# A change to a kernel

A Trainium2 kernel in raw Bass. Each change is traced through the code before it is run; then its result is given, and at the end why.

## The inputs

From the reference program:

~~~python
D_MODEL = 1024
BATCH = 1
SEQ = 1024
DEPTH = 1
N_MIXERS = 2
N_LAYERS_A = (DEPTH + N_MIXERS - 1) // N_MIXERS
N_LAYERS_B = DEPTH // N_MIXERS
N_META = 16
D_RNN = D_MODEL
N_LRU_BLOCKS = 4
LRU_BLOCK = D_RNN // N_LRU_BLOCKS
CONV_WIDTH = 4
LRU_C = 8.0
HEAD_DIM = 64
N_Q_HEADS = D_MODEL // HEAD_DIM
N_KV_HEADS = 4
Q_PER_KV = N_Q_HEADS // N_KV_HEADS
WINDOW = 128
QKV_WIDTH = (N_Q_HEADS + 2 * N_KV_HEADS) * HEAD_DIM
N_BUCKETS = 32
MAX_EXACT = N_BUCKETS // 2
MAX_DISTANCE = WINDOW
N_EXPERTS = 64
TOP_K = 8
N_GROUPS = 8
TOPK_GROUPS = 4
D_EXPERT = 256
D_SHARED = 256
ROUTED_SCALE = 2.5
EXPERT_BLOCK = 256
ALPHA = (2 * DEPTH) ** 0.25
BETA = (8 * DEPTH) ** -0.25
LN_EPS = 1e-5
kernel_name = "hybrid_rglru_swa_sink_moe_deepnorm"
_drawn_inputs = setup_inputs
def setup_inputs(seed: int = 0) -> dict:
    key = jax.random.key(seed)
    ks = jax.random.split(key, 24)
    f32 = jnp.float32
    nrm = lambda k, s, sc: jax.random.normal(k, s, f32) * sc
    u = jax.random.uniform(ks[8], (N_LAYERS_A, D_RNN), f32, minval=0.9, maxval=0.999)
    s8 = u ** (1.0 / LRU_C)
    a_param = jnp.log(s8) - jnp.log1p(-s8)
    return {
        "x": nrm(ks[0], (BATCH, SEQ, D_MODEL), 1.0),
        "meta_tokens": nrm(ks[1], (N_META, D_MODEL), 1.0),
        "rg_w_in": nrm(ks[2], (N_LAYERS_A, D_MODEL, 2 * D_RNN), D_MODEL ** -0.5),
        "rg_b_in": nrm(ks[3], (N_LAYERS_A, 2 * D_RNN), 0.01),
        "rg_conv_w": nrm(ks[4], (N_LAYERS_A, CONV_WIDTH, D_RNN), CONV_WIDTH ** -0.5),
        "rg_conv_b": nrm(ks[5], (N_LAYERS_A, D_RNN), 0.01),
        "rg_w_gates": nrm(ks[6], (N_LAYERS_A, N_LRU_BLOCKS, LRU_BLOCK, 2 * LRU_BLOCK), LRU_BLOCK ** -0.5),
        "rg_b_gates": nrm(ks[7], (N_LAYERS_A, N_LRU_BLOCKS, 2 * LRU_BLOCK), 0.01),
        "rg_a_param": a_param,
        "rg_w_out": nrm(ks[9], (N_LAYERS_A, D_RNN, D_MODEL), D_RNN ** -0.5 * BETA),
        "attn_w_qkv": nrm(ks[10], (N_LAYERS_B, D_MODEL, QKV_WIDTH), D_MODEL ** -0.5),
        "attn_sinks": nrm(ks[11], (N_LAYERS_B, N_Q_HEADS), 1.0),
        "attn_w_o": nrm(ks[12], (N_LAYERS_B, N_Q_HEADS * HEAD_DIM, D_MODEL), (N_Q_HEADS * HEAD_DIM) ** -0.5 * BETA),
        "rel_bias_table": nrm(ks[13], (N_BUCKETS, N_Q_HEADS), 0.5),
        "ln_gain": 1.0 + nrm(ks[14], (DEPTH, 2, D_MODEL), 0.02),
        "ln_bias": nrm(ks[15], (DEPTH, 2, D_MODEL), 0.02),
        "router_w": nrm(ks[16], (DEPTH, D_MODEL, N_EXPERTS), D_MODEL ** -0.5),
        "router_bias": nrm(ks[17], (DEPTH, N_EXPERTS), 0.01),
        "expert_w_gu": nrm(ks[18], (DEPTH, N_EXPERTS, D_MODEL, 2 * D_EXPERT), D_MODEL ** -0.5),
        "expert_w_down": nrm(ks[19], (DEPTH, N_EXPERTS, D_EXPERT, D_MODEL), D_EXPERT ** -0.5 * BETA),
        "shared_w_gu": nrm(ks[20], (DEPTH, D_MODEL, 2 * D_SHARED), D_MODEL ** -0.5),
        "shared_w_down": nrm(ks[21], (DEPTH, D_SHARED, D_MODEL), D_SHARED ** -0.5 * BETA),
    }
def setup_inputs(seed=0):
    import zlib
    import numpy as np
    out = dict(_drawn_inputs(seed))
    spreads = {}
    factors = {'rg_b_gates': 16.76}
    for name, (base, spread) in spreads.items():
        noise = np.random.default_rng([zlib.crc32(name.encode()), seed]).standard_normal(out[name].shape)
        drawn = base * np.exp(spread * noise) if base else spread * noise
        out[name] = __import__('jax').numpy.asarray(drawn.astype(out[name].dtype))
    for name, factor in factors.items():
        out[name] = (out[name] * factor).astype(out[name].dtype)
    return out
~~~

## The kernel

This version passes the check below. Parts that the changes do not touch are left out, as marked.

~~~python
import math
import concourse.bass as bass
import numpy as np
from concourse import mybir
from concourse.alu_op_type import AluOpType as ALU
ACT = mybir.ActivationFunctionType
AX = mybir.AxisListType.X
F32 = mybir.dt.float32
F32R = mybir.dt.float32r
BF16 = mybir.dt.bfloat16
I32 = mybir.dt.int32
U32 = mybir.dt.uint32
P = 128
D = 1024
KT = D // P
N_META = 16
SEQ = 1024
L = N_META + SEQ
CHUNK = 348
LP = 3 * CHUNK
TILES = -(-L // P)
ROWS = [min(P, L - i * P) for i in range(TILES)]
LRU_BLOCKS = 4
LB = D // LRU_BLOCKS
# ... lines 25 to 27 left out
E = 64
# ... lines 29 to 32 left out
F = 256
FT = F // P
# ... lines 35 to 38 left out
BLOCK = 164
REST = BLOCK - P
NB_MAX = -(-L // BLOCK)
STRIDE = NB_MAX * BLOCK
LIST_COLS = -(-((E + 1) * STRIDE + 2 * BLOCK) // P)
LIST = LIST_COLS * P
T_MAX = E + (L * TOP_K) // BLOCK + 1
WINDOW = 256
assert WINDOW >= BLOCK and WINDOW & (WINDOW - 1) == 0
ROW_TILES = -(-(L + WINDOW) // P)
ALL_ROWS = ROW_TILES * P
# ... lines 50 to 55 stand in the diff
class SbufMap:
    def __init__(self, nc):
        self.nc = nc
        self.base = -(-nc.sbuf_base // 64) * 64
    def at(self, name, offset, shape, dtype):
        return self.nc.alloc_sbuf_tensor_at(name, list(shape), dtype, offset=self.base + offset)
class Chain:
    def __init__(self, eng, sem):
        self.eng, self.sem, self.n = eng, sem, 0
# ... lines 65 to 72 left out
def build(nc, hT, h_rows, w_in, chan, w_gates, w_out, ln, router_w, router_b, w_gu, w_down,
          sh_gu, sh_down, out):
    m = SbufMap(nc)
    sem = lambda name: nc.alloc_semaphore(name)
    bank = nc.alloc_psum_tensor("bank", [P, 8, 512], F32)
    h1_rows = nc.dram_tensor("h1_rows", (ALL_ROWS, D), F32).ap()
    expert_list = nc.dram_tensor("expert_list", (LIST, 2), I32).ap()
    routed_rows = nc.dram_tensor("routed_rows", (ALL_ROWS, D), F32).ap()
# ... lines 81 to 103 left out
    entries = [m.at(f"entries{j}", 203328 + 32 * j, [P, 2, 2], I32) for j in range(2)]
    to_row = [m.at(f"to_row{j}", 203392 + 32 * j, [P, 2], I32) for j in range(2)]
    weight = [m.at(f"weight{j}", 203456 + 32 * j, [P, 2], F32) for j in range(2)]
    blank = m.at("blank", 183136, [P, D], F32)
# ... lines 108 to 127 left out
    wout_raw = m.at("wout_raw", 0, [P, KT, D], F32)
    wout_lo = m.at("wout_lo", 0, [P, KT, D], F32R)
    wout_hi = m.at("wout_hi", 33408, [P, KT, D], F32R)
    z_hi = [m.at(f"z_hi{j}", 66816 + 4096 * j, [P, KT, P], F32R) for j in range(2)]
    z_lo = [m.at(f"z_lo{j}", 75008 + 4096 * j, [P, KT, P], F32R) for j in range(2)]
    h_in = m.at("h_in", 83200, [P, D], F32)
    hot = m.at("hot", 87296, [P, TOP_K, E], F32)
    picked = m.at("picked", 89344, [P, TOP_K, E], F32)
    ln_b = m.at("ln_b", 91392, [P, 2, D], F32)
# ... lines 137 to 139 left out
    top_of = m.at("top_of", 66176, [P, GROUPS, 8], F32)
    rowval = m.at("rowval", 66432, [P, E], F32)
    small = m.at("small", 211648, [P, 10, 8], F32)
    idx_u = m.at("idx_u", 211968, [P, 2, 8], U32)
    ghot = m.at("ghot", 212032, [P, TOP_GROUPS, GROUPS], F32)
# ... lines 145 to 164 stand in the diff
    up_lo = m.at("up_lo", 29824, [P, STEPS, BLOCK], F32)
# ... lines 166 to 174 stand in the diff
    blank_ready, routed_cleared = sem("blank_ready"), sem("routed_cleared")
    y_stored = [sem(f"y_stored{j}") for j in range(2)]
    par_loaded = sem("par_loaded")
    hT_loaded = [sem(f"hT_loaded{k}") for k in range(KT)]
    hT_hi_ready, hT_lo_ready = sem("hT_hi_ready"), sem("hT_lo_ready")
# ... lines 180 to 198 left out
    def in_col(n, j):
        return (D if j < LT else 0) + n * LB + (j % LT) * P
    N_IN = 2 * LT * LRU_BLOCKS
    PER = 4 * LT
    with nc.Block() as block:
        @block.sync
        def _(sp):
# ... lines 206 to 229 left out
            sp.dma_start(expert_list.rearrange("(p c) w -> p c w", p=P), pads[:, :, :]
                         ).then_inc(list_cleared, 16)
            sp.dma_start(routed_rows.rearrange("(p r) d -> p r d", p=P),
                         blank[:, :].unsqueeze(1).to_broadcast([P, ROW_TILES, D])
# ... lines 234 to 242 left out
        def _(pool):
# ... lines 244 to 264 left out
            for b in range(2):
                s.step(pool.memset(entries[b][:, :, :], 0))
            pool.wait_ge(blank_ready, 1)
            pool.dma_start(h1_rows[L:, :].rearrange("(p r) d -> p r d", p=ROWS[-1]),
                           blank[0:ROWS[-1], :].unsqueeze(1).to_broadcast(
                               [ROWS[-1], (ALL_ROWS - L) // ROWS[-1], D])).then_inc(y_stored[1], 16)
# ... lines 271 to 291 left out
        def _(pe):
            for n in range(LRU_BLOCKS):
                for j in range(PER):
# ... lines 295 to 310 left out
                    for k in range(kt):
# ... lines 312 to 314 left out
                        for c in range(3):
                            last = split_product(
                                pe, bank[:, b0 + c, 0:CHUNK],
                                [a[:, k, c0:c0 + P] for a in w],
                                [a[:, k, c * CHUNK:(c + 1) * CHUNK] for a in x],
# ... lines 320 to 322 left out
        def _(act):
            rows3 = lambda a: a.rearrange("p (c t) -> p c t", c=3)
            def psum_tile(s):
                act.wait_ge(tile_done, s + 1)
                b0 = 3 * (s % 2)
                return bank[:, b0:b0 + 3, 0:CHUNK]
# ... lines 329 to 403 left out
        def _(dve):
# ... lines 405 to 421 left out
            s.step(dve.tensor_tensor(r, e, r, ALU.mult))
            s.step(dve.tensor_tensor(q2, r, r, ALU.mult))
            s.step(dve.tensor_scalar(v, q2, 1.0 / 19, 1.0 / 17, ALU.mult, ALU.add))
            for d in (15, 13, 11, 9, 7, 5, 3, 1):
                s.step(dve.tensor_tensor(v, v, q2, ALU.mult))
                s.step(dve.tensor_scalar(v, v, 1.0 / d, None, ALU.add))
            s.step(dve.scalar_tensor_tensor(v, v, 2.0, r, ALU.mult, ALU.mult))
            s.step(dve.tensor_scalar(r, a, -1.0, 0.0, ALU.mult, ALU.max))
            s.step(dve.tensor_tensor(v, v, r, ALU.add))
            s.step(dve.tensor_scalar(lru_coef[:, 0, :], v, -LRU_C, None, ALU.mult))
            dve.tensor_scalar(lru_coef[:, 1, :], v, LRU_C, None, ALU.mult).then_inc(coef_ready, 1)
            for n in range(LRU_BLOCKS):
                for c in range(LT):
# ... lines 435 to 437 left out
                    s.step(dve.tensor_scalar(xc[:, c, :], xr[:, c, 0:LP], cw(0),
                                             par[:, C_CB + ch:C_CB + ch + 1], ALU.mult, ALU.add))
                    for k in range(1, CONV):
                        s.step(dve.scalar_tensor_tensor(xc[:, c, :], xr[:, c, k:k + LP], cw(k),
                                                        xc[:, c, :], ALU.mult, ALU.add))
# ... lines 443 to 446 left out
                for c in range(LT):
                    dve.wait_ge(th_ready, LT * n + c + 1)
                    s.step(dve.tensor_tensor(gate_a[:, c, :], decay[:, c, :], decay[:, c, :],
                                             ALU.mult))
                    dve.scalar_tensor_tensor(th[:, c, :], gate_a[:, c, :], 1.0, th[:, c, :],
                                             ALU.add, ALU.mult).then_inc(mult2_ready, 1)
                for c in range(LT):
                    s.step(dve.tensor_tensor(gate_x[:, c, :], xc[:, c, :], gate_x[:, c, :],
                                             ALU.mult))
                    dve.wait_ge(mult_ready, LT * n + c + 1)
                    s.step(dve.tensor_tensor(gate_x[:, c, :], gate_x[:, c, :], th[:, c, :],
                                             ALU.mult))
                    s.step(dve.tensor_tensor_scan(xc[:, c, :], decay[:, c, :], gate_x[:, c, :],
                                                  0.0, ALU.mult, ALU.add))
                    ch = n * LT + c
                    dve.tensor_tensor(zT[:, ch, :], zT[:, ch, :], xc[:, c, :], ALU.mult
# ... lines 463 to 465 left out
    h_loaded, h_used = sem("h_loaded"), sem("h_used")
    z_hi_ready, z_lo_ready = sem("z_hi_ready"), sem("z_lo_ready")
    z_clear = sem("z_clear")
    mix_ready, var_ready, std_ready = sem("mix_ready"), sem("var_ready"), sem("std_ready")
# ... lines 470 to 473 left out
    h1_stored = sem("h1_stored")
    place_ready, listed = sem("place_ready"), sem("listed")
    pool_steps = pool_n[0]
    cols = lambda i: slice(i * P, i * P + ROWS[i])
    sh_loaded = sem("sh_loaded")
# ... lines 479 to 481 left out
    sh_up, sh_act, sh_ready = sem("sh_up"), sem("sh_act"), sem("sh_ready")
    hid_clear = sem("hid_clear")
    x_turned, up_done, down_done = sem("x_turned"), sem("up_done"), sem("down_done")
    entries_free = sem("entries_free")
    xT_moved, hid_ready, hid_step = sem("xT_moved"), sem("hid_ready"), sem("hid_step")
    y_act, y_dve, ysb_free = sem("y_act"), sem("y_dve"), sem("ysb_free")
    rows3 = lambda a: a.rearrange("p (c t) -> p c t", c=3)
    wgu_loaded = [sem(f"wgu_loaded{j}") for j in range(2)]
    wd_loaded = [sem(f"wd_loaded{j}") for j in range(2)]
# ... lines 491 to 496 stand in the diff
    PARTS = 4
    part_k = lambda part: slice(part * KT // PARTS, (part + 1) * KT // PARTS)
    sp_pass, pool_pass = sem("sp_pass"), sem("pool_pass")
    def blocks_to_run(eng):
        return eng.value_load(sched_row[0:1, 2:3], min_val=E, max_val=T_MAX + 1)
    def of_block(eng, t, what, top):
        return eng.value_load(sched_row[0:1, bass.ds(t * 4 + what, 1)], min_val=0, max_val=top)
    with nc.Block() as block:
        @block.sync
        def _(sp):
            sp.dma_start(ln_b[:, :, :], ln[0:2, :].unsqueeze(0).to_broadcast([P, 2, D])
                         ).then_inc(b_loaded, 16)
            sp.dma_start(rw[:, :, :], router_w.rearrange("(k p) e -> p k e", p=P)
# ... lines 510 to 515 stand in the diff
                if i >= 1:
# ... lines 517 to 525 stand in the diff
            sp.wait_ge(sched_ready, 3)
            sp.dma_start(sched_dram, sched_i[:, :]).then_inc(sched_stored, 16)
            sp.wait_ge(sched_stored, 16)
            sp.dma_start(sched_row[:, :], sched_dram.rearrange("(o b) c -> o (b c)", o=1)
                         ).then_inc(sched_loaded, 16)
# ... lines 531 to 546 stand in the diff
                    sp.dma_start(wgu_raw[b][:, :, :],
                                 w_gu[bass.ds(e, 1)].rearrange("o (k p) c -> p (o k) c", p=P)
                                 ).then_inc(wgu_loaded[b], 16)
                    sp.wait_ge(down_done, t * STEPS + STEPS)
                    sp.sem_inc(sp_pass, 1)
# ... lines 552 to 557 stand in the diff
            s.n = pool_steps
            pool.memset(h1T[:, :, L:LP], 0.0).then_inc(z_clear, 1)
            pool.wait_ge(list_cleared, 16)
            def enlist(i):
                r = ROWS[i]
                pool.wait_ge(place_ready, i + 1)
                for j in range(TOP_K):
                    pool.indirect_dma_start(
                        out=expert_list,
                        out_offset=bass.IndirectOffsetOnAxis(ap=place[0:r, i, j:j + 1], axis=0),
                        in_=entry[0:r, i, j, :], in_offset=None).then_inc(listed, 16)
            for i, r in enumerate(ROWS):
# ... lines 570 to 572 left out
                s.step(pool.tensor_tensor(h1[0:r, i, :], h1[0:r, i, :], ln_b[0:r, 0, :], ALU.mult))
                pool.tensor_tensor(h1[0:r, i, :], h1[0:r, i, :], ln_b[0:r, 1, :], ALU.add
# ... lines 575 to 577 left out
            pool.wait_ge(z_lo_ready, TILES)
# ... lines 579 to 583 left out
            def fetch(t, b, i):
                pool.wait_ge(entries_loaded[b], i * 16 + 32)
                pool.wait_ge(x_turned, t * STEPS + STEPS)
                pool.sem_inc(pool_pass, 1)
                for half, r in enumerate((P, REST)):
                    pool.indirect_dma_start(
                        out=xg[b][0:r, half, :], out_offset=None, in_=h1_rows,
                        in_offset=bass.IndirectOffsetOnAxis(ap=entries[b][0:r, half, 0:1],
                                                            axis=0)).then_inc(gathered[b], 16)
            def keep_rows(b):
                pool.tensor_copy(to_row[b][:, :], entries[b][:, :, 0])
                pool.tensor_copy(weight[b][:, :], entries[b][:, :, 1].bitcast(F32)).then_inc(entries_free, 1)
# ... lines 596 to 598 left out
            pool.wait_ge(h1_stored, 16 * TILES)
# ... lines 600 to 603 left out
            with pool.Fori(0, n, 2) as i:
                for b in range(2):
                    t = i + b
                    pool.wait_ge(wd_hi_ready, t * FT + FT)
                    pool.sem_inc(pool_pass, 1)
                    pool.tensor_tensor(wd_lo[b][:, :, :], wd_raw[b][:, :, :],
# ... lines 610 to 613 left out
                    pool.sem_inc(ysb_free, 1)
                    pool.wait_ge(gathered[1 - b], i * 16 + 32 + 32 * b)
                    pool.sem_inc(pool_pass, 1)
                    keep_rows(1 - b)
                    pool.wait_ge(entries_free, t + 4)
                    pool.wait_ge(y_act, t * 2 + 4)
                    pool.wait_ge(y_dve, t * 2 + 4)
                    pool.sem_inc(pool_pass, 1)
                    for half, r in enumerate((P, REST)):
                        pool.indirect_dma_start(
                            out=routed_rows,
                            out_offset=bass.IndirectOffsetOnAxis(ap=to_row[b][0:r, half:half + 1],
                                                                 axis=0),
                            in_=ysb[b][0:r, half, :], in_offset=None, compute_op=ALU.add
                            ).then_inc(y_stored[b], 16)
        @block.tensor
        def _(pe):
            def mix(i):
                if i >= 2:
                    pe.wait_ge(h_used, i - 1)
                pe.wait_ge(z_hi_ready, i + 1)
                pe.wait_ge(z_lo_ready, i + 1)
                for k in range(KT):
# ... lines 637 to 639 left out
                    for n in range(2):
                        mm = split_product(pe, bank[:, 2 * (i % 2) + n, :],
# ... lines 642 to 644 left out
                mm.then_inc(mix_ready, 1)
            def turn(i):
                r = ROWS[i]
# ... lines 648 to 652 left out
                for k in range(KT):
                    mm = pe.transpose(bank[:, 4 + k // 4, (k % 4) * P:(k % 4) * P + r],
                                      h1[0:r, i, k * P:(k + 1) * P], ident[0:r, 0:r])
                mm.then_inc(turned, 1)
            def logits(i):
                r = ROWS[i]
# ... lines 659 to 663 left out
                for k in range(KT):
                    mm = pe.matmul(bank[0:r, 6 + i % 2, 0:E], h1T[:, k, cols(i)], rw[:, k, :],
                                   start=(k == 0), stop=(k == KT - 1))
                mm.then_inc(logits_ready, 1)
            def rank(i):
                r = ROWS[i]
                pe.wait_ge(mask_ready, i + 1)
                pe.matmul(bank[0:r, 6 + i % 2, E:2 * E], ones[:, 0:r], cum[:, i % 2, :],
# ... lines 672 to 701 stand in the diff
            pe.wait_ge(rank_read, TILES)
# ... lines 703 to 711 stand in the diff
            def turn_block(t, b, groups):
                for q in groups:
                    pe.wait_ge(xT_moved, t * QX + max(q, 1))
                    for k in (2 * q, 2 * q + 1):
                        o = (k % 2) * BLOCK
                        pe.transpose(bank[:, 4 + q % 2, o:o + P], xg[b][:, 0, k * P:(k + 1) * P],
                                     ident[:, :])
                        mm = pe.transpose(bank[:, 4 + q % 2, o + P:o + BLOCK],
                                          xg[b][0:REST, 1, k * P:(k + 1) * P],
                                          ident[0:REST, 0:REST])
                    mm.then_inc(x_turned, 1)
# ... lines 723 to 726 left out
            with pe.Fori(0, n, 2) as i:
                for b in range(2):
                    t = i + b
                    pe.wait_ge(wgu_hi_ready, t * PARTS + PARTS)
                    pe.wait_ge(wgu_lo_ready, t * PARTS + 3 * PARTS)
                    pe.wait_ge(hid_ready, t * 2 + 2)
                    for f in range(FT):
                        for half in range(2):
                            for k in range(KT):
                                if f == 0 and half == 0 and k % 2 == 0:
                                    pe.wait_ge(xT_moved, t * QX + k // 2 + 2)
                                c = half * F + f * P
                                pe.matmul(bank[:, 2 * f + half, 0:2 * BLOCK],
                                          wgu_hi[b][:, k, c:c + P],
                                          xT[:, k, :, :].rearrange("p h t -> p (h t)"),
                                          start=(k == 0), stop=False)
                                mm = pe.matmul(bank[:, 2 * f + half, 0:BLOCK],
                                               wgu_lo[b][:, k, c:c + P], xT[:, k, 0, :],
                                               start=False, stop=(k == KT - 1))
                            mm.then_inc(up_done, 1)
                    pe.wait_ge(gathered[1 - b], i * 16 + 32 + 32 * b)
                    for half in range(2):
                        turn_block(t + 1, 1 - b, (2 * half, 2 * half + 1))
                        if half == 0:
                            pe.wait_ge(wd_hi_ready, t * FT + FT)
                            pe.wait_ge(wd_lo_ready, t + 1)
                        for k in range(FT):
                            if half == 0:
                                pe.wait_ge(hid_ready, t * 2 + k + 3)
                            for c in range(2):
                                if k == 0:
                                    pe.wait_ge((y_act, y_dve)[c], t * 2 + half + 2)
                                mm = split_product(
                                    pe, bank[:, 6 + c, :],
                                    [h[:, k, half * P:(half + 1) * P] for h in (hid_hi, hid_lo)],
                                    [w[b][:, k, c * 512:(c + 1) * 512] for w in (wd_hi, wd_lo)],
                                    k == 0, k == FT - 1)
                                if k == FT - 1:
                                    mm.then_inc(down_done, 1)
        @block.scalar
        def _(act):
            def split_z(i):
                r = ROWS[i]
                if i >= 2:
                    act.wait_ge(mix_ready, i - 1)
# ... lines 772 to 775 left out
            for i in range(TILES + 2):
                if i < TILES:
                    r = ROWS[i]
# ... lines 779 to 782 left out
                if 0 <= i - 1 < TILES:
                    t, r = i - 1, ROWS[i - 1]
# ... lines 785 to 787 left out
                    act.activation(h1T[:, :, cols(t)],
                                   bank[:, 4:6, :].rearrange("p b (k t) -> p (b k) t", t=P)[:, :, 0:r],
                                   ACT.Copy).then_inc(h1T_moved, 1)
                if 0 <= i - 2:
                    t, r = i - 2, ROWS[i - 2]
# ... lines 793 to 795 left out
                    act.activation(scores[0:r, :], bank[0:r, 6 + t % 2, 0:E], ACT.Sigmoid
                                   ).then_inc(scores_ready, 1)
            for f in range(FT):
                act.wait_ge(sh_up, 2 * f + 1)
                act.activation(rows3(sg[:, f, :]), bank[:, 0:3, 0:CHUNK], ACT.Silu
                               ).then_inc(sh_act, 1)
            def move_xT(t, groups):
                for q in groups:
                    act.wait_ge(x_turned, t * STEPS + SEED + q + 1)
                    act.activation(xT[:, 2 * q:2 * q + 2, 0, :],
                                   bank[:, 4 + q % 2, 0:2 * BLOCK].rearrange(
                                       "p (k t) -> p k t", k=2), ACT.Copy
                                   ).then_inc(xT_hi_ready, 1)
            def wgu_part(b, part):
                k = part_k(part)
                act.activation(wgu_hi[b][:, k, :], wgu_raw[b][:, k, :], ACT.Copy
                               ).then_inc(wgu_hi_ready, 1)
            def wd_part(b, k):
                act.activation(wd_hi[b][:, k, :], wd_raw[b][:, k, :], ACT.Copy
                               ).then_inc(wd_hi_ready, 1)
            def up_part(t, j):
                act.wait_ge(up_done, t * STEPS + SEED + j + 1)
                act.activation(up_lo[:, j, :], bank[:, j, BLOCK:2 * BLOCK], ACT.Copy
                               ).then_inc(up_lo_ready, 1)
# ... lines 820 to 826 stand in the diff
            for part in range(PARTS):
                wgu_part(0, part)
            act.wait_ge(wd_loaded[0], 16)
# ... lines 830 to 835 stand in the diff
                    act.wait_ge(wgu_loaded[1 - b], i * 8 + 16 + 16 * b)
                    wgu_part(1 - b, 0)
                    wgu_part(1 - b, 1)
                    up_part(t, 0)
                    wgu_part(1 - b, 2)
# ... lines 841 to 846 left out
                    act.wait_ge(wd_loaded[1 - b], i * 8 + 16 + 16 * b)
# ... lines 848 to 850 left out
                    act.wait_ge(entries_free, t + 3)
                    for half, r in enumerate((P, REST)):
                        move_xT(t + 1, (2 * half, 2 * half + 1))
                        act.wait_ge(down_done, t * STEPS + SEED + 2 * half + 1)
                        act.activation(ysb[b][0:r, half, 0:512], bank[0:r, 6, :], ACT.Copy,
                                       scale=weight[b][0:r, half:half + 1]).then_inc(y_act, 1)
                        if half == 0:
                            wd_part(1 - b, 1)
        @block.vector
        def _(dve):
            s = Chain(dve, dve_step)
            s.n = dve_steps[-1]
            def split_z(i):
                r = ROWS[i]
                dve.wait_ge(z_hi_ready, i + 1)
                dve.tensor_tensor(z_lo[i % 2][:, :, 0:r], zT[:, :, cols(i)],
                                  z_hi[i % 2][:, :, 0:r].bitcast(F32), ALU.subtract
                                  ).then_inc(z_lo_ready, 1)
            def norm_begin(i):
                r = ROWS[i]
                dve.wait_ge(mix_ready, i + 1)
                dve.wait_ge(h_loaded, 16 * (i + 1))
                dve.scalar_tensor_tensor(
                    h1[0:r, i, :].rearrange("p (b n) -> p b n", b=2),
                    h_in[0:r, :].rearrange("p (b n) -> p b n", b=2), ALPHA,
                    bank[0:r, 2 * (i % 2):2 * (i % 2) + 2, :], ALU.mult, ALU.add
                    ).then_inc(h_used, 1)
                dve.wait_ge(h_used, i + 1)
                s.step(dve.bn_stats(stats[0:r, 0, :], h1[0:r, i, 0:512]))
                s.step(dve.bn_stats(stats[0:r, 1, :], h1[0:r, i, 512:D]))
# ... lines 881 to 883 left out
            def norm_end(i):
                r = ROWS[i]
                dve.wait_ge(std_ready, i + 1)
                s.step(dve.reciprocal(rstd[0:r, 1:2], rstd[0:r, 0:1]))
                dve.tensor_scalar(h1[0:r, i, :], h1[0:r, i, :], mv[0:r, 0:1], rstd[0:r, 1:2],
                                  ALU.subtract, ALU.mult).then_inc(centred, 1)
            def route(i):
                r = ROWS[i]
# ... lines 892 to 901 left out
                s.step(dve.tensor_tensor(
                    ghot[0:r, :, :],
                    iota_e[0:r, 0:GROUPS].unsqueeze(1).to_broadcast([r, TOP_GROUPS, GROUPS]),
                    sm(2)[:, 0:TOP_GROUPS].unsqueeze(2).to_broadcast([r, TOP_GROUPS, GROUPS]),
# ... lines 906 to 908 left out
                s.step(dve.tensor_scalar(sm(4), sm(3), -1.0, BIG, ALU.add, ALU.mult))
                by_group = choice[0:r, :].rearrange("p (g m) -> p g m", g=GROUPS)
                wide = lambda v: v.unsqueeze(2).to_broadcast([r, GROUPS, GSIZE])
                s.step(dve.tensor_tensor(by_group, by_group, wide(sm(3)), ALU.mult))
# ... lines 913 to 916 left out
                s.step(dve.tensor_tensor(
                    hot[0:r, :, :], iota_e[0:r, :].unsqueeze(1).to_broadcast([r, TOP_K, E]),
                    expert[0:r, :].unsqueeze(2).to_broadcast([r, TOP_K, E]), ALU.is_equal))
                s.step(dve.tensor_tensor(
                    picked[0:r, :, :], hot[0:r, :, :],
                    scores[0:r, :].unsqueeze(1).to_broadcast([r, TOP_K, E]), ALU.mult))
# ... lines 923 to 926 left out
                s.step(dve.tensor_scalar(entry[0:r, i, :, 1].bitcast(F32), sm(7), sm(8)[:, 2:3], ROUTED_SCALE,
                                         ALU.mult, ALU.mult))
# ... lines 929 to 931 left out
            def places(i):
                r = ROWS[i]
                dve.wait_ge(rank_ready, i + 1)
                dve.tensor_tensor(rowval[0:r, :], list_start[0:r, :],
                                  bank[0:r, 6 + i % 2, E:2 * E], ALU.add).then_inc(rank_read, 1)
# ... lines 937 to 940 left out
                s.step(dve.tensor_tensor(
                    picked[0:r, :, :], hot[0:r, :, :],
                    rowval[0:r, :].unsqueeze(1).to_broadcast([r, TOP_K, E]), ALU.mult))
# ... lines 944 to 961 left out
            def gate_shared(f):
                dve.wait_ge(sh_act, f + 1)
                dve.wait_ge(sh_up, 2 * f + 2)
                dve.tensor_tensor(rows3(sh[:, f, :]), rows3(sg[:, f, :]), bank[:, 3:6, 0:CHUNK],
                                  ALU.mult).then_inc(sh_ready, 1)
            gate_shared(0)
# ... lines 968 to 970 left out
            dve.tensor_copy(n_tok, bank[:, 7, 0:E]).then_inc(sched_ready, 1)
            dve.wait_ge(sched_ready, 1)
            s.step(dve.tensor_scalar(n_blk, n_tok, float(BLOCK), 1.0, ALU.is_gt, ALU.add))
            for k in range(2, NB_MAX):
                s.step(dve.scalar_tensor_tensor(n_blk, n_tok, float(k * BLOCK), n_blk, ALU.is_gt,
                                                ALU.add))
            s.step(dve.memset(one, 1.0))
            s.step(dve.tensor_tensor_scan(ends, one, n_blk, 0.0, ALU.mult, ALU.add))
            s.step(dve.tensor_scalar(done, ends, block_id[:, 0:1], None, ALU.is_le))
            s.step(dve.tensor_reduce(sc(0), done, AX, ALU.add))
            s.step(dve.tensor_tensor(part, n_blk, done, ALU.mult))
            s.step(dve.tensor_reduce(sc(1), part, AX, ALU.add))
            s.step(dve.tensor_tensor(sc(2), block_id[:, 0:1], sc(1), ALU.subtract))
            s.step(dve.tensor_scalar(sc(3), sc(0), float(STRIDE), None, ALU.mult))
            s.step(dve.scalar_tensor_tensor(sc(4), sc(2), float(BLOCK), sc(3), ALU.mult, ALU.add))
# ... lines 986 to 989 left out
            s.step(dve.tensor_copy(sched_i[:, 3:4], sc(6)))
            s.step(dve.tensor_scalar(sched_i[:, 2:3], sched_i[:, 3:4], 1, 1,
                                     ALU.logical_shift_right, ALU.logical_shift_left))
            dve.sem_inc(sched_ready, 2)
            for done_sem, count in ((up_done, SEED), (down_done, SEED), (x_turned, SEED),
# ... lines 995 to 1002 stand in the diff
                dve.wait_ge(wgu_hi_ready, t * PARTS + part + 1)
                dve.tensor_tensor(wgu_lo[b][:, k, :], wgu_raw[b][:, k, :],
                                  wgu_hi[b][:, k, :].bitcast(F32), ALU.subtract
                                  ).then_inc(wgu_lo_ready, 1)
            def xT_lo(t, groups):
                for q in groups:
                    dve.wait_ge(xT_hi_ready, t * QX + q + 1)
                    dve.tensor_tensor(xT[:, 2 * q:2 * q + 2, 1, :],
                                      bank[:, 4 + q % 2, 0:2 * BLOCK].rearrange(
# ... lines 1012 to 1014 left out
            def up_part(t, j):
                dve.wait_ge(up_lo_ready, t * STEPS + j + 1)
                dve.tensor_tensor(up_sum[:, j, :], up_lo[:, j, :], bank[:, j, 0:BLOCK], ALU.add
                                  ).then_inc(up_summed, 1)
            def hidden(t, f):
                dve.wait_ge(gate_ready, t * 2 + f + 1)
                dve.wait_ge(up_summed, t * STEPS + 2 * f + 2)
                dve.tensor_tensor(hid[:, f, :], gact[:, f, :], up_sum[:, 2 * f + 1, :],
                                  ALU.mult).then_inc(hid_step, 1)
                dve.tensor_tensor(hid_hi[:, f, 0:BLOCK], gact[:, f, :], up_sum[:, 2 * f + 1, :],
                                  ALU.mult).then_inc(dve_hi, 1)
                dve.wait_ge(hid_step, t * 2 + f + 3)
                dve.wait_ge(dve_hi, t * 2 + f + 1)
                dve.tensor_tensor(hid_lo[:, f, 0:BLOCK], hid[:, f, :],
                                  hid_hi[:, f, 0:BLOCK].bitcast(F32), ALU.subtract
                                  ).then_inc(hid_ready, 1)
            dve.wait_ge(h1_stored, 16 * TILES)
            dve.wait_ge(sched_loaded, 16)
            n = blocks_to_run(dve)
# ... lines 1034 to 1039 stand in the diff
                    t = i + b
                    wgu_part(t + 1, 1 - b, 0)
                    up_part(t, 0)
                    wgu_part(t + 1, 1 - b, 1)
                    up_part(t, 1)
                    dve.wait_ge(down_done, t * STEPS + SEED)
# ... lines 1046 to 1052 left out
                    dve.wait_ge(ysb_free, t + 1)
                    dve.wait_ge(entries_free, t + 3)
                    for half, r in enumerate((P, REST)):
                        if half:
                            xT_lo(t + 1, (2, 3))
                        dve.wait_ge(down_done, t * STEPS + SEED + 2 * half + 2)
# ... lines 1059 to 1065 stand in the diff
    sh_down_done, sh_read, summed = sem("sh_down_done"), sem("sh_read"), sem("summed")
    var2_ready, std2_ready, rstd2_ready = sem("var2_ready"), sem("std2_ready"), sem("rstd2_ready")
    normed2, gained = sem("normed2"), sem("gained")
    out_ready, out_stored = sem("out_ready"), sem("out_stored")
    ORDER = [TILES - 1] + list(range(TILES - 1))
# ... lines 1071 to 1083 stand in the diff
                        sp.dma_start(routed[0:ROWS[j], j, :], routed_rows[cols(j), :]
                                     ).then_inc(routed_ready[j], 16)
            for n, i in enumerate(ORDER):
                lo = N_META if i == 0 else 0
                sp.wait_ge(out_ready, n + 1)
                sp.dma_start(out[i * P + lo - N_META:i * P + ROWS[i] - N_META, :],
                             h1[lo:ROWS[i], i, :]).then_inc(out_stored, 16)
            sp.wait_ge(out_stored, 16 * TILES)
        @block.gpsimd
        def _(pool):
            n = blocks_to_run(pool)
            for b in range(2):
# ... lines 1096 to 1106 stand in the diff
        def _(pe):
            pe.wait_ge(sdn_loaded, 16)
            for n, i in enumerate(ORDER):
                r = ROWS[i]
                if n >= 4:
                    pe.wait_ge(sh_read, n - 3)
                for c in range(2):
                    for k in range(FT):
                        mm = pe.matmul(bank[0:r, 2 * (n % 4) + c, :], sh[:, k, cols(i)],
                                       sdn[:, k, c * 512:(c + 1) * 512],
                                       start=(k == 0), stop=(k == FT - 1))
                mm.then_inc(sh_down_done, 1)
        @block.scalar
        def _(act):
            for n, i in enumerate(ORDER):
                r = ROWS[i]
# ... lines 1123 to 1125 left out
                x = h1[0:r, i, :]
                act.activation(x, x, ACT.Identity, bias=mv[0:r, 0:1], scale=rstd[0:r, 1:2]
                               ).then_inc(normed2, 1)
        @block.vector
        def _(dve):
            s = Chain(dve, dve_step)
            s.n = dve_steps[-1]
            def add_shared(n):
                i = ORDER[n]
                dve.wait_ge(sh_down_done, n + 1)
                dve.wait_ge(h1_ready[i], 16)
                halves = h1[0:ROWS[i], i, :].rearrange("p (b n) -> p b n", b=2)
# ... lines 1138 to 1150 stand in the diff
                dve.wait_ge(sh_read, n + 1)
                dve.wait_ge(routed_ready[i], 16)
                dve.tensor_tensor(x, x, routed[0:r, i, :], ALU.add).then_inc(summed, 1)
                dve.wait_ge(summed, n + 1)
# ... lines 1155 to 1161 stand in the diff
                if n + 1 < TILES:
                    add_shared(n + 1)
                dve.wait_ge(std2_ready, n + 1)
# ... lines 1165 to 1171 stand in the diff
           shared_w_down):
    import concourse.bacc as bacc
    from concourse.bass_utils import run_bass_kernel_spmd
    h = np.concatenate([np.asarray(meta_tokens), np.asarray(x)[0]], axis=0)
    per_channel = lambda a: np.asarray(a).reshape(-1, P).T
    arrays = {
# ... lines 1178 to 1184 left out
        "ln": np.stack([np.asarray(ln_gain)[0, 0], np.asarray(ln_bias)[0, 0],
# ... lines 1186 to 1188 left out
        "w_gu": np.asarray(expert_w_gu)[0],
        "w_down": np.asarray(expert_w_down)[0],
        "sh_gu": np.asarray(shared_w_gu)[0],
        "sh_down": np.asarray(shared_w_down)[0],
# ... lines 1193 to 1197 left out
    out = nc.dram_tensor("out", (SEQ, D), F32, kind="ExternalOutput").ap()
    build(nc, *args, out)
    r = run_bass_kernel_spmd(nc, [{f"in_{k}": a for k, a in arrays.items()}], core_ids=[0])
    return r.results[0]["out"].reshape(1, SEQ, D)
~~~

## The check

Each version is built for the chip and then run in the instruction-level simulator with its race detector on. The run must end, and the outputs must be finite and agree with the reference within bounds. A version can fail by a data race, a semaphore race, a deadlock, NaN or inf, wrong values, a read of memory that it has not written, or a refusal by the build. The simulator fills memory that was never written with NaN and refuses most reads of bytes that still belong to an earlier tile.

## Change 1, to the kernel above

~~~diff
--- before.py
+++ after.py
@@ -50,6 +50,7 @@
 QX = KT // 2
 STEPS = 4
 SEED = 2 * STEPS
+assert FT == 2 and 2 * CHUNK <= (TILES - 2) * P
 assert STEPS == QX == 2 * FT == 2 * (D // 512)
 C_BIN, C_CW, C_CB, C_BG, C_AP = 0, 16, 48, 56, 72
 C_N = 80
@@ -145,20 +146,20 @@
     expert = m.at("expert", 212160, [P, TOP_K], F32)
     h1T = m.at("h1T", 132992, [P, KT, LP], F32)
     h1 = m.at("h1", 166432, [P, TILES, D], F32)
-    sgu = m.at("sgu", 0, [P, KT, 2 * F], F32)
+    sgu = m.at("sgu", 99584, [P, KT, 2 * F], F32)
     sg = m.at("sg", 24576, [P, FT, LP], F32)
     sh = m.at("sh", 32960, [P, FT, LP], F32)
     cnt = m.at("cnt", 123392, [P, 6, E], F32)
     sched = m.at("sched", 124928, [P, 8], F32)
     sched_i = m.at("sched_i", 124960, [P, 4], I32)
     wgu_raw = [m.at(f"wgu_raw{j}", 41472 + 16384 * j, [P, KT, 2 * F], F32) for j in range(2)]
-    wgu_lo = [m.at(f"wgu_lo{j}", 166432 + 16384 * j, [P, KT, 2 * F], F32R) for j in range(2)]
-    wgu_hi = [m.at(f"wgu_hi{j}", 132992 + 16384 * j, [P, KT, 2 * F], F32R) for j in range(2)]
+    wgu_lo = [m.at(f"wgu_lo{j}", (182816, 149376)[j], [P, KT, 2 * F], F32R) for j in range(2)]
+    wgu_hi = [m.at(f"wgu_hi{j}", (166432, 132992)[j], [P, KT, 2 * F], F32R) for j in range(2)]
     wd_raw = [m.at(f"wd_raw{j}", 74240 + 16384 * j, [P, FT, D], F32) for j in range(2)]
     wd_lo = [m.at(f"wd_lo{j}", 74240 + 16384 * j, [P, FT, D], F32R) for j in range(2)]
     wd_hi = [m.at(f"wd_hi{j}", 74240 + 16384 * j + 8192, [P, FT, D], F32R) for j in range(2)]
-    xg = [m.at(f"xg{j}", 107008 + 8192 * j, [P, 2, D], F32) for j in range(2)]
-    ysb = [m.at(f"ysb{j}", 8192 * j, [P, 2, D], F32) for j in range(2)]
+    xg = [m.at(f"xg{j}", 8192 * j, [P, 2, D], F32) for j in range(2)]
+    ysb = [m.at(f"ysb{j}", 107008 + 8192 * j, [P, 2, D], F32) for j in range(2)]
     xT = m.at("xT", 16384, [P, KT, 2, BLOCK], F32R)
     gact = m.at("gact", 27136, [P, FT, BLOCK], F32)
     hid = m.at("hid", 28480, [P, FT, BLOCK], F32)
@@ -166,9 +167,9 @@
     up_sum = m.at("up_sum", 125056, [P, STEPS, BLOCK], F32)
     hid_hi = m.at("hid_hi", 128000, [P, FT, 2 * P], F32R)
     hid_lo = m.at("hid_lo", 130048, [P, FT, 2 * P], F32R)
-    routed = m.at("routed", 41472, [P, TILES, D], F32)
-    ln_f = m.at("ln_f", 139776, [P, 2, D], F32)
-    sdn = m.at("sdn", 147968, [P, FT, D], F32)
+    routed = m.at("routed", 74240, [P, TILES, D], F32)
+    ln_f = m.at("ln_f", 66048, [P, 2, D], F32)
+    sdn = m.at("sdn", 57856, [P, FT, D], F32)
     consts_ready = sem("consts_ready")
     places_ready, pads_ready = sem("places_ready"), sem("pads_ready")
     list_cleared = sem("list_cleared")
@@ -491,6 +492,7 @@
     entries_loaded = [sem(f"entries_loaded{j}") for j in range(2)]
     gathered = [sem(f"gathered{j}") for j in range(2)]
     wd_hi_ready, wd_lo_ready = sem("wd_hi_ready"), sem("wd_lo_ready")
+    lnf_loaded, sdn_loaded = sem("lnf_loaded"), sem("sdn_loaded")
     gate_ready, dve_hi = sem("gate_ready"), sem("dve_hi")
     wgu_hi_ready, wgu_lo_ready = sem("wgu_hi_ready"), sem("wgu_lo_ready")
     xT_hi_ready, up_lo_ready, up_summed = sem("xT_hi_ready"), sem("up_lo_ready"), sem("up_summed")
@@ -510,6 +512,10 @@
                          ).then_inc(b_loaded, 16)
             sp.dma_start(rbias[:, :], router_b.to_broadcast([P, E])).then_inc(b_loaded, 16)
             for i, r in enumerate(ROWS):
+                if i == TILES - 1:
+                    sp.wait_ge(z_lo_ready, TILES)
+                    sp.dma_start(sgu[:, :, :], sh_gu.rearrange("(k p) c -> p k c", p=P)
+                                 ).then_inc(sh_loaded, 16)
                 if i:
                     sp.wait_ge(h_used, i)
                 sp.dma_start(h_in[0:r, :], h_rows[i * P:i * P + r, :]).then_inc(h_loaded, 16)
@@ -517,9 +523,6 @@
                     sp.wait_ge(norm_ready, i)
                     sp.dma_start(h1_rows[cols(i - 1), :], h1[0:ROWS[i - 1], i - 1, :]
                                  ).then_inc(h1_stored, 16)
-            sp.wait_ge(mix_ready, TILES)
-            sp.dma_start(sgu[:, :, :], sh_gu.rearrange("(k p) c -> p k c", p=P)
-                         ).then_inc(sh_loaded, 16)
             i = TILES - 1
             sp.wait_ge(norm_ready, TILES)
             sp.dma_start(h1_rows[cols(i), :], h1[0:ROWS[i], i, :]).then_inc(h1_stored, 16)
@@ -531,16 +534,18 @@
             sp.wait_ge(sched_loaded, 16)
             sp.wait_ge(listed, 16 * TILES * TOP_K)
             n = blocks_to_run(sp)
-            with sp.Fori(0, n + 2, 2) as i:
+            def load_entries(t, b):
+                row = of_block(sp, t, 0, LIST - BLOCK)
+                sp.wait_ge(entries_free, t + 1)
+                sp.sem_inc(sp_pass, 1)
+                sp.dma_start(entries[b][:, 0, :], expert_list[bass.ds(row, P), :]
+                             ).then_inc(entries_loaded[b], 16)
+                sp.dma_start(entries[b][0:REST, 1, :], expert_list[bass.ds(row + P, REST), :]
+                             ).then_inc(entries_loaded[b], 16)
+            with sp.Fori(0, n, 2) as i:
                 for b in range(2):
                     t = i + b
-                    row = of_block(sp, t, 0, LIST - BLOCK)
-                    sp.wait_ge(entries_free, t + 1)
-                    sp.sem_inc(sp_pass, 1)
-                    sp.dma_start(entries[b][:, 0, :], expert_list[bass.ds(row, P), :]
-                                 ).then_inc(entries_loaded[b], 16)
-                    sp.dma_start(entries[b][0:REST, 1, :], expert_list[bass.ds(row + P, REST), :]
-                                 ).then_inc(entries_loaded[b], 16)
+                    load_entries(t, b)
                     e = of_block(sp, t, 1, E - 1)
                     sp.wait_ge(wgu_lo_ready, t * PARTS + PARTS)
                     sp.sem_inc(sp_pass, 1)
@@ -552,6 +557,20 @@
                     sp.dma_start(wd_raw[b][:, :, :],
                                  w_down[bass.ds(e, 1)].rearrange("o (k p) c -> p (o k) c", p=P)
                                  ).then_inc(wd_loaded[b], 16)
+            load_entries(n, 0)
+            sp.wait_ge(wgu_lo_ready, n * PARTS + PARTS)
+            sp.sem_inc(sp_pass, 1)
+            sp.dma_start(wgu_raw[0][:, 0, 0:16], w_gu[0, 0:P, 0:16]).then_inc(wgu_loaded[0], 16)
+            load_entries(n + 1, 1)
+            sp.wait_ge(wgu_lo_ready, n * PARTS + 2 * PARTS)
+            sp.sem_inc(sp_pass, 1)
+            sp.dma_start(sdn[:, :, :], sh_down.rearrange("(k p) c -> p k c", p=P)
+                         ).then_inc(sdn_loaded, 16)
+            sp.dma_start(ln_f[:, :, :], ln[2:4, :].unsqueeze(0).to_broadcast([P, 2, D])
+                         ).then_inc(lnf_loaded, 16)
+            sp.wait_ge(down_done, n * STEPS + STEPS)
+            sp.sem_inc(sp_pass, 1)
+            sp.dma_start(wd_raw[0][:, 0, 0:16], w_down[0, 0:P, 0:16]).then_inc(wd_loaded[0], 16)
         @block.gpsimd
         def _(pool):
             s = Chain(pool, pool_step)
@@ -672,30 +691,35 @@
                           start=True, stop=False)
                 pe.matmul(bank[0:r, 6 + i % 2, E:2 * E], tri[0:r, 0:r], mask[0:r, :],
                           start=False, stop=True).then_inc(rank_ready, 1)
-            def shared_up(f, half):
-                if f:
+            def shared_up(f, half, c):
+                if f and c == 0:
                     pe.wait_ge((sh_act, sh_ready)[half], f)
                 for k in range(KT):
-                    for c in range(3):
-                        mm = pe.matmul(bank[:, 3 * half + c, 0:CHUNK],
-                                       sgu[:, k, half * F + f * P:half * F + (f + 1) * P],
-                                       h1T[:, k, c * CHUNK:(c + 1) * CHUNK],
-                                       start=(k == 0), stop=(k == KT - 1))
-                mm.then_inc(sh_up, 1)
+                    mm = pe.matmul(bank[:, 3 * half + c, 0:CHUNK],
+                                   sgu[:, k, half * F + f * P:half * F + (f + 1) * P],
+                                   h1T[:, k, c * CHUNK:(c + 1) * CHUNK],
+                                   start=(k == 0), stop=(k == KT - 1))
+                if c == 2:
+                    mm.then_inc(sh_up, 1)
             for i in range(TILES + 3):
                 if i < TILES:
                     mix(i)
+                if i == TILES:
+                    pe.wait_ge(sh_loaded, 16)
+                    pe.wait_ge(h_used, TILES)
+                    for c in range(2):
+                        shared_up(0, 0, c)
                 if 0 <= i - 1 < TILES:
                     turn(i - 1)
                 if 0 <= i - 2 < TILES:
                     logits(i - 2)
                 if i == TILES + 1:
-                    pe.wait_ge(sh_loaded, 16)
                     pe.wait_ge(h1T_moved, TILES)
-                    pe.wait_ge(h_used, TILES)
-                    shared_up(0, 0)
+                    for half, c in ((0, 2), (1, 0), (1, 1)):
+                        shared_up(0, half, c)
                 if i == TILES + 2:
-                    shared_up(0, 1)
+                    shared_up(0, 1, 2)
+                    shared_up(1, 0, 0)
                 if 0 <= i - 3:
                     rank(i - 3)
             r, t = ROWS[-1], TILES - 1
@@ -703,9 +727,8 @@
             pe.matmul(bank[:, 7, 0:E], ones[:, :], cum[:, t % 2, :], start=True, stop=False)
             pe.matmul(bank[:, 7, 0:E], ones[0:r, :], mask[0:r, :], start=False, stop=True
                       ).then_inc(count_ready, 1)
-            for f in range(1, FT):
-                for half in range(2):
-                    shared_up(f, half)
+            for half, c in ((0, 1), (0, 2), (1, 0), (1, 1), (1, 2)):
+                shared_up(1, half, c)
             pe.wait_ge(sh_act, FT)
             pe.wait_ge(sh_ready, FT)
             pe.wait_ge(sched_ready, 1)
@@ -820,7 +843,7 @@
             def silu(t, f):
                 act.wait_ge(up_summed, t * STEPS + 2 * f + 1)
                 act.activation(gact[:, f, :], up_sum[:, 2 * f, :], ACT.Silu).then_inc(gate_ready, 1)
-            act.wait_ge(sh_up, 2 * FT)
+            act.wait_ge(h1_stored, 16 * TILES)
             act.wait_ge(sched_loaded, 16)
             n = blocks_to_run(act)
             act.wait_ge(wgu_loaded[0], 16)
@@ -830,6 +853,7 @@
             for k in range(FT):
                 wd_part(0, k)
             move_xT(0, range(QX))
+            act.wait_ge(sh_up, 2 * FT)
             with act.Fori(0, n, 2) as i:
                 for b in range(2):
                     t = i + b
@@ -995,8 +1019,6 @@
                                     (entries_free, 2), (xT_moved, 1), (hid_ready, FT),
                                     (hid_step, FT), (wgu_lo_ready, 2 * PARTS), (y_act, 2), (y_dve, 2), (ysb_free, 1)):
                 dve.sem_inc(done_sem, count)
-            for f in range(1, FT):
-                gate_shared(f)
             dve_steps.append(s.n)
             def wgu_part(t, b, part):
                 k = part_k(part)
@@ -1034,6 +1056,8 @@
             dve.wait_ge(hid_clear, 2)
             for part in range(PARTS):
                 wgu_part(0, 0, part)
+            for f in range(1, FT):
+                gate_shared(f)
             xT_lo(0, range(QX))
             with dve.Fori(0, n, 2) as i:
                 for b in range(2):
@@ -1059,7 +1083,6 @@
                         dve.tensor_scalar(ysb[b][0:r, half, 512:D], bank[0:r, 7, :],
                                           weight[b][0:r, half:half + 1], None, ALU.mult
                                           ).then_inc(y_dve, 1)
-    lnf_loaded, sdn_loaded = sem("lnf_loaded"), sem("sdn_loaded")
     stores_done = sem("stores_done")
     h1_ready = [sem(f"h1_ready{i}") for i in range(TILES)]
     routed_ready = [sem(f"routed_ready{i}") for i in range(TILES)]
@@ -1071,13 +1094,8 @@
     with nc.Block() as block:
         @block.sync
         def _(sp):
-            sp.dma_start(sdn[:, :, :], sh_down.rearrange("(k p) c -> p k c", p=P)
-                         ).then_inc(sdn_loaded, 16)
             for n, i in enumerate(ORDER):
                 sp.dma_start(h1[0:ROWS[i], i, :], h1_rows[cols(i), :]).then_inc(h1_ready[i], 16)
-                if n == 1:
-                    sp.dma_start(ln_f[:, :, :], ln[2:4, :].unsqueeze(0).to_broadcast([P, 2, D])
-                                 ).then_inc(lnf_loaded, 16)
                 if n == 3:
                     sp.wait_ge(stores_done, 1)
                     for j in ORDER:
@@ -1096,11 +1114,15 @@
                 pool.wait_ge(y_stored[b], n * 16 + 16 * b)
                 pool.wait_ge(gathered[b], n * 16 + 32)
                 pool.wait_ge(entries_loaded[b], n * 16 + 32)
-                pool.wait_ge(wgu_loaded[b], n * 8 + 16)
-                pool.wait_ge(wd_loaded[b], n * 8 + 16)
+                pool.wait_ge(wgu_loaded[b], n * 8 + 16 * (1 - b))
+                pool.wait_ge(wd_loaded[b], n * 8 + 16 * (1 - b))
             pool.sem_inc(stores_done, 1)
             for n, i in enumerate(ORDER):
                 x = h1[0:ROWS[i], i, :]
+                pool.wait_ge(normed2, n + 1)
+                if n == 0:
+                    pool.wait_ge(lnf_loaded, 16)
+                pool.tensor_tensor(x, x, ln_f[0:ROWS[i], 0, :], ALU.mult).then_inc(gained, 1)
                 pool.wait_ge(gained, n + 1)
                 pool.tensor_tensor(x, x, ln_f[0:ROWS[i], 1, :], ALU.add).then_inc(out_ready, 1)
         @block.tensor
@@ -1138,13 +1160,6 @@
                 b = 2 * (n % 4)
                 dve.scalar_tensor_tensor(halves, halves, ALPHA, bank[0:ROWS[i], b:b + 2, :],
                                          ALU.mult, ALU.add).then_inc(sh_read, 1)
-            def gain(n):
-                i = ORDER[n]
-                x = h1[0:ROWS[i], i, :]
-                dve.wait_ge(normed2, n + 1)
-                if n == 0:
-                    dve.wait_ge(lnf_loaded, 16)
-                dve.tensor_tensor(x, x, ln_f[0:ROWS[i], 0, :], ALU.mult).then_inc(gained, 1)
             add_shared(0)
             for n, i in enumerate(ORDER):
                 r, x = ROWS[i], h1[0:ROWS[i], i, :]
@@ -1155,7 +1170,7 @@
                 dve.bn_stats(stats[0:r, 0, :], x[:, 0:512])
                 s.step(dve.bn_stats(stats[0:r, 1, :], x[:, 512:D]))
                 if n:
-                    gain(n - 1)
+                    dve.wait_ge(normed2, n)
                 s.step(dve.bn_aggr(mv[0:r, :], stats[0:r, :, :]))
                 dve.tensor_scalar(rstd[0:r, 0:1], mv[0:r, 1:2], LN_EPS, None, ALU.add
                                   ).then_inc(var2_ready, 1)
@@ -1165,7 +1180,6 @@
                 s.step(dve.reciprocal(rstd[0:r, 1:2], rstd[0:r, 0:1]))
                 dve.scalar_tensor_tensor(mv[0:r, 0:1], mv[0:r, 0:1], -1.0, rstd[0:r, 1:2],
                                          ALU.mult, ALU.mult).then_inc(rstd2_ready, 1)
-            gain(TILES - 1)
 def kernel(x, meta_tokens, rg_w_in, rg_b_in, rg_conv_w, rg_conv_b, rg_w_gates, rg_b_gates,
            rg_a_param, rg_w_out, attn_w_qkv, attn_sinks, attn_w_o, rel_bias_table, ln_gain,
            ln_bias, router_w, router_bias, expert_w_gu, expert_w_down, shared_w_gu,
~~~

### Trace

1. The diff in order.
- Assert on FT and CHUNK.
- `sgu` 0 -> 99584; `wgu_hi` and `wgu_lo` move; `xg` and `ysb` swap places; `routed`, `ln_f` and `sdn` move.
- `lnf_loaded`/`sdn_loaded` created earlier.
- SP loads `sgu` at tile 8, after `z_lo_ready`, instead of after `mix_ready`.
- SP block loop is n trips instead of n+2, with a tail of dummy loads plus `sdn` and `ln_f`.
- PE `shared_up` split by column chunk c (banks 0..5) and spread over iterations.
- Act wait on `sh_up` moved below the first block's splits; DVE `gate_shared(1)` moved below `wgu_part(0, 0, part)`.
- Last block: `sdn`/`ln_f` loads removed, pool counts changed, gain multiply moved from DVE to pool.

2. Early chunks on PE. TILES = 9; the assert gives 696 <= 896. At i = 9, c = 0 and 1 read h1T columns 0..695, which are tiles 0..5. The waits inside `logits` are left out; `logits(6)` at i = 8 reads tile 6. Banks 0 and 1 held mix(8), closed by `pe.wait_ge(h_used, TILES)`. At i = 10, banks 2, 3 and 4 follow `h1T_moved` 9, which covers the turn banks 4 and 5. At i = 11, bank 5 follows as well.

3. Can `shared_up(1,0,0)` at i = 11 hang? It waits `sh_act` 1. Act needs `sh_up` 1, given by (0,0,2) at i = 10, and scores(8) needs logits(8), also at i = 10. Increment order of `sh_up` is (0,0), (0,1), (1,0), (1,1), giving 1, 2, 3, 4, as act and DVE expect. (1,1,0) waits `sh_ready` 1 from `gate_shared(0)`, which DVE runs before its count copy. No cycle appears.

4. `sgu` load. It occupies 99584..115968, from the end of `ln_b` (91392 + 8192). h1T starts at 132992, and zT's allocation is left out; 33408 bytes from 99584 would end exactly there. `z_lo_ready` 9 follows DVE's last read of zT, and DVE waits `z_hi_ready` 9 first, so both readers are done. SP holds back only the h_in load of tile 8, and split_z(8) does not use that load. The load's start is ordered on the lines printed.

5. Moved weight buffers. `wgu_hi[0]` is 166432..182816 and `wgu_lo[0]` is 182816..199200, both over h1 tiles 0..7. Act now waits `h1_stored` 144 before writing, and act itself moved every turned tile, so the PE reads are over. `wgu_hi[1]` and `wgu_lo[1]` cover 132992..165760, over h1T. Act writes `wgu_hi[1]` only after `act.wait_ge(sh_up, 2 * FT)` before its loop, and DVE's lo part waits `wgu_hi_ready`. These close.

6. xT is 16384..26880. sg f = 0 is 24576..28752, and its reader is `gate_shared(0)`. PE turns block 0 after `pe.wait_ge(sh_ready, FT)`, so `move_xT(0)` comes after both gates. `xg` at 0..16384 lies over wout_lo, and the gathers follow `h1_stored`, hence every mix. `ysb` at 107008..123392 lies over the upper part of `sgu`, and is written from `down_done` of real blocks, after PE has finished its shared products. These close too.

7. Who else overlaps `sgu`? `wd_raw[1]` is 74240 + 16384 = 90624, to 107008. The overlap with `sgu` is 99584..107008, 7424 bytes, in rows k = 0..3 of `sgu`. Is the load of `wd_raw[1]` ordered after PE's last read of `sgu`?
 SP at t = 0: `entries_free` 1, `wgu_lo_ready` 4, `down_done` 4. At t = 1: `entries_free` t + 1 = 2, `wgu_lo_ready` 1*4 + 4 = 8, `down_done` 1*4 + 4 = 8. DVE seeds exactly these: `(entries_free, 2)`, `(wgu_lo_ready, 2 * PARTS)` = 8, `(down_done, SEED)` = 8. All three waits at t = 1 are met by the seeds alone, with no PE block finished.

8. The seeds' own place. DVE adds them after `gate_shared(0)`, the count copy and the schedule arithmetic. `gate_shared(0)` needs `sh_up` 2, and the count copy reads bank 7, whose matmuls PE issues before `for half, c in ((0, 1), (0, 2), (1, 0), (1, 1), (1, 2))`. Those five `shared_up(1, ...)` calls read all k of `sgu` after that. DVE's wait for them is `gate_shared(1)`, which comes after the seeds.

9. SP's last waits before the loop are `sched_ready` 3, `sched_stored`, `sched_loaded` and `listed` 16*9*8 = 1152. The schedule chain comes from the same DVE point as the seeds. `listed` comes from pool's `enlist`, which waits `place_ready`, set from `rank` results obtained before the five calls. Some pool lines around the enlist calls and three DVE lines before the count copy are left out; no printed line there waits for `sh_up` 4 or `sh_ready` 2. PE's own waits on `sh_act` and `sh_ready` protect PE's later work, not SP.

10. Second trip in order. SP issues wgu_raw[0], wd_raw[0] (74240..90624, clear of `sgu`), wgu_raw[1], then wd_raw[1]. SP does not wait for its earlier weight loads to land, and the Trainium skill's DMA page says ordering comes only from a completion semaphore that is waited on. PE meanwhile has up to 5*8 = 40 fp32 matmuls of 348 columns left, and each of the five calls reads rows 0..3. The write to 99584..107008 and these reads are unordered. With the old `sgu` at 0..16384 this overlap did not exist.

11. Middle and tail of the loop. For n even, the tail loads `entries` n and n+1 and a small wgu and wd load into buffer 0. `wgu_loaded[0]` gets n/2 + 1 loads = 8n + 16 and `wgu_loaded[1]` gets 8n, matching `n * 8 + 16 * (1 - b)`. Act's last wait, b = 1 and i = n - 2, is 8(n-2) + 32 = 8n + 16, met. `sdn` 57856..66048 and `ln_f` 66048..74240 fill wgu_raw[1]; `wgu_lo_ready` n*4 + 8 means all parts of blocks 0..n-1 are done, so that buffer is free.

12. Last block. `routed` 74240..111104 is loaded after `stores_done`. Pool multiplies by gain after `normed2`, waits its own `gained`, then adds; operands are SBUF only. DVE keeps `dve.wait_ge(normed2, n)` before overwriting `mv`. These close.

13. Weighing: the column-chunk order, counts and tail hold. The one fault is the `wd_raw[1]` DMA of block 1 landing on `sgu` while PE may still read it, with only DVE's seeds between them. It is a data race on the printed lines, and could also spoil shared-expert values, but the race comes first. Only a left-out wait on pool or DVE could order it.

Verdict before the run: it fails with a data race (chance of passing: 22 in 100).

### Result

The version read memory that it had not written, or went out of bounds.

~~~text
RuntimeError: Attempt to read data for sbuf tensor wd_raw0_136 (id: 93) accessed memory that's potentially conflicting with
  - wd_lo0_138 (line 62, 
~~~

## Trying a fix

The message reports a read of `wd_raw0` whose bytes also belong to `wd_lo0`; it is cut inside the `wd_lo0` entry, whose "line 62" belongs to that entry. Both start at 74240, and [P, FT, D] F32 is 8192 bytes, so `wd_lo[0]` wholly replaces `wd_raw[0]` in every even block. In block n - 1, b = 1, act waits `wd_loaded[0]` for 8n + 16 and runs `wd_part(0, k)` over both rows of 1024. The new tail loads only `wd_raw[0][:, 0, 0:16]`: 64 of 8192 bytes, so the rest is still `wd_lo[0]` of block n - 2. The repair tried here loads all that act reads. The short `wgu_raw[0]` load has no such fault, since `wgu_lo` and `wgu_hi` lie elsewhere. `wd_raw[1]` ends at 98816, below `sgu`, contrary to step 7.

~~~diff
--- before.py
+++ after.py
@@ -571,5 +571,7 @@
             sp.wait_ge(down_done, n * STEPS + STEPS)
             sp.sem_inc(sp_pass, 1)
-            sp.dma_start(wd_raw[0][:, 0, 0:16], w_down[0, 0:P, 0:16]).then_inc(wd_loaded[0], 16)
+            sp.dma_start(wd_raw[0][:, :, :],
+                         w_down[0:1].rearrange("o (k p) c -> p (o k) c", p=P)
+                         ).then_inc(wd_loaded[0], 16)
         @block.gpsimd
         def _(pool):
~~~

The full load rewrites 74240..82432 as `wd_raw[0]` before act's last `wd_part(0, k)`. Its wait, `down_done` at n * 4 + 4, counts the seeds plus blocks 0 to n - 2, so PE has finished with `wd_lo[0]`. It still adds one increment of 16, so act's and pool's counts hold, and pool waits for it before `routed` is loaded there. No space changes. The remaining risk is a fault in the moved buffers that this early stop hid. Chance of passing: 87 in 100.

The patched version passed the check.

The run confirms that the full load ends the refusal; the patched version was not run on a chip. Of act's two calls for block n, the one for row 0 stands in left-out lines; the printed `wd_part(1 - b, 1)` alone reads row 1, of which the short load wrote nothing. The patch only quiets the check: no printed matmul reads block n's `wd_hi[0]`, so the outputs are computed as before. It gives up the change's short tail load for `wd_raw[0]`, 1 MiB now against 8 KiB. Skipping act's `wd_part` for block n would mend it at the reader.

## Why change 1 failed

The rule is the checker's, in its message: most reads under one name are refused while another name was the last to write the bytes. Before the change, `sp.Fori(0, n + 2, 2)` reloaded all of `wd_raw[0]` for phantom block n. The old bytes are ordered by `down_done` and `wd_loaded`, and their product is never used, so by the code a chip's output would be unharmed (not run).

The trace in hindsight. Step 11 went wrong. It passed "a small wgu and wd load into buffer 0" on semaphore counts alone and never asked which bytes `wd_part(1 - b, k)` reads afterwards. The printed addresses of `wd_raw` and `wd_lo`, with the slice `[:, 0, 0:16]`, show the fault.

Step 7 took the stride of 16384 bytes for the size of `wd_raw[1]`. Step 10 repeated the error with `wd_raw[0]` ending at 90624 instead of 82432. The tile that does overlap `sgu` is `wd_hi[1]`, 98816..107008, and act writes it only after `act.wait_ge(sh_up, 2 * FT)`, by which time PE has finished with `sgu`. The race forecast in step 13 therefore does not exist, and the patched version, with the same addresses and waits, passes the race detector. Whether the seeds alone release SP is irrelevant to `sgu`. Step 13 also says that the counts and tail hold; the counts do, but the tail is where the fault lies. Step 4 says that SP holds back only the `h_in` load of tile 8; the store of h1 tile 7 stands behind the same wait, which does no harm.

To carry over. When a dummy load for a phantom loop trip is shortened, compare its slice with everything the last trip reads under that name, and check whether another name wrote those bytes since. Take a tile's extent from its shape, not from the stride between buffers.
